# A change to a kernel

A Trainium2 kernel in raw Bass. Each change is traced through the code before it is run; then its result is given, and at the end why.

## The inputs

From the reference program:

~~~python
D_MODEL = 1024
BATCH = 1
SEQ = 256
DEPTH = 2
GRID_W = 64
CTX_LEN = 256
HEAD_DIM = 64
N_HEADS_A = 8
N_KV_A = 2
N_HEADS_B = 8
N_HEADS_C = 8
N_KV_C = 2
MIX_WIDTH = HEAD_DIM * (N_HEADS_A + N_HEADS_B + N_HEADS_C)
Q_BLOCK = 128
NB_ROWS = 8
NB_COLS = 16
WINDOW = 128
ROPE_THETA = 10000.0
EPS = 1e-6
IN_SIZES = (
    N_HEADS_A * HEAD_DIM, N_KV_A * HEAD_DIM, N_KV_A * HEAD_DIM,
    N_HEADS_B * HEAD_DIM, N_HEADS_B * HEAD_DIM, N_HEADS_B * HEAD_DIM,
    N_HEADS_C * HEAD_DIM, N_KV_C * HEAD_DIM, N_KV_C * HEAD_DIM,
    MIX_WIDTH,
)
IN_WIDTH = sum(IN_SIZES)
NSA_HEADS = 8
NSA_KV_GROUPS = 2
NSA_REP = NSA_HEADS // NSA_KV_GROUPS
CMP_LEN = 32
CMP_STRIDE = 16
CMP_HIDDEN = 128
SEL_BLOCK = 64
SEL_TOPK = 16
WINDOW_2 = 512
MOBA_HEADS = 8
MOBA_BLOCK = 256
MOBA_TOPK = 3
D_FF = 2816
NEG = -1e30
TINY = 1e-30
FORCE_BONUS = 1e4
NSA_WIDTH = NSA_HEADS * HEAD_DIM
NSA_KV_WIDTH = NSA_KV_GROUPS * HEAD_DIM
MOBA_WIDTH = MOBA_HEADS * HEAD_DIM
def setup_inputs(seed=0):
    out = dict(first_inputs(seed))
    for name, value in second_inputs(seed + 1).items():
        if name != "x":
            out[name + "_2"] = value
    return out
def setup_inputs(seed=0):
    import zlib
    import numpy as np
    out = dict(_drawn_inputs(seed))
    spreads = {}
    factors = {'q_norm_a': 8.0,
     'k_norm_a': 8.0,
     'rpb_b': 8.0,
     'sink_c': 8.0,
     'ffn1_norm_2': 8.0,
     'mix_norm_2': 8.0,
     'cmpk_pos_2': 8.0,
     'cmpv_pos_2': 12.953,
     'ffn2_norm_2': 8.0,
     'final_norm_2': 31.999}
    for name, (base, spread) in spreads.items():
        noise = np.random.default_rng([zlib.crc32(name.encode()), seed]).standard_normal(out[name].shape)
        drawn = base * np.exp(spread * noise) if base else spread * noise
        out[name] = __import__('jax').numpy.asarray(drawn.astype(out[name].dtype))
    for name, factor in factors.items():
        out[name] = (out[name] * factor).astype(out[name].dtype)
    return out
~~~

## The kernel

This version passes the check below. Parts that the changes do not touch are left out, as marked.

~~~python
from contextlib import ExitStack
from dataclasses import asdict, dataclass
import numpy as np
import concourse.bass as bass
from concourse import mybir
F32 = mybir.dt.float32
F32R = mybir.dt.float32r
ACT = mybir.ActivationFunctionType
ALU = mybir.AluOpType
AX = mybir.AxisListType
P = 128
D = 1024
KT = D // P
T = 256
# ... lines 15 to 23 left out
FF = 2816
FT = FF // P
NCMP = 16
PAN = 2048
PW = 256
NB = PAN // PW
# ... lines 30 to 41 left out
DOWN_PANELS = FT * D // PAN
# ... lines 43 to 81 left out
def block2_stages():
    down = Stage("down1", 0, panels=DOWN_PANELS, steps=4, ticks=DOWN_PANELS + 3)
    return [Stage("norm1", 0, norms=1, xtiles=8), Stage("up1", 0, panels=FT, steps=FT, ticks=FT), down,
            Stage("norm2", 0, norms=1, xtiles=8),
# ... lines 86 to 98 left out
    at = dict.fromkeys(COUNTED, 0)
# ... lines 100 to 110 left out
        s.at = dict(at)
# ... lines 112 to 117 left out
ONE, TWO, START2, PER_LAYER = plan()
# ... lines 119 to 135 left out
PANEL_TICK, STEP_TICK = tick_tables()
# ... lines 137 to 139 left out
def k_x(k):
    return k if k < LAYERS else k - 1
def qkv_places(mixer, j):
    if mixer == "B":
        return [((Q1, K1, V1)[j // 2], (j % 2) * PW, 0, PW)]
    return [(Q1, j * PW, 0, PW)] if j < 2 else [(K1, 0, 0, P), (V1, 0, P, P)]
def bcast(ap, axis, n):
    dims = [list(d) for d in ap.ap]
    return bass.AP(ap.tensor, ap.offset, dims[:axis] + [[0, n]] + dims[axis:])
# ... lines 149 to 155 stand in the diff
assert START2["steps"] % 2 == 0 and PER_LAYER["steps"] % 2 == 0
CONST = {}
_at = 0
for _name, _n in (("ones", P), ("sel", 2), ("eps", 1), ("ident", P), ("tri_le", P), ("tri_ge", P), ("near", 2 * T),
                  ("cos1", TT * HALF), ("sin1", TT * HALF), ("nsin1", TT * HALF),
                  ("cos2", TT * HALF), ("sin2", TT * HALF), ("nsin2", TT * HALF),
# ... lines 162 to 169 left out
SMALL2 = {"n1": (0, 8), "n2": (8, 16), "n3": (16, 24), "pos": (24, 56), "w2k": (56, 120), "w2v": (120, 184)}
# ... lines 171 to 175 left out
def program(nc, ctx, xin, smallg, small1, small2, consts, rpb, weights, out):
    def sb(name, cols, dt=F32):
        return ctx.enter_context(nc.sbuf_tensor(name, [P, cols], dt))
    def sem(name):
        return ctx.enter_context(nc.semaphore(name))
    raw = sb("raw_panels", 2 * PAN)
    whi = sb("panels_hi", 2 * PAN, F32R)
# ... lines 183 to 190 stand in the diff
    kT = sb("kT_split", 2 * 2048, F32R)
    gates = sb("gates", 2048)
    bias = sb("near_bias", 2 * 512)
    cst = sb("consts_sb", NCONST)
    sm1 = sb("small1_sb", LAYERS * NSMALL1)
    sm2all = sb("small2_layers", LAYERS * NSMALL2)
    sm2 = sb("small2_sb", NSMALL2)
    smg = sb("smallg_sb", NSMALLG)
    mod = sb("modulation", LAYERS * 48)
    moda = sb("modulation_scale", LAYERS * 16)
    rs = sb("token_scale", T)
    rcol = sb("token_scale_columns", 2)
    warm = sb("table_scratch", 1)
    stats = sb("softmax_stats", 4 * 8)
# ... lines 205 to 214 left out
    psum = ctx.enter_context(nc.psum_tensor("bank", [P, 8 * 512], F32))
# ... lines 216 to 220 left out
    loaded = [sem(f"panel_loaded{i}") for i in range(2)]
    hi_ready, lo_ready = sem("panel_hi_ready"), sem("panel_lo_ready")
    tick = sem("pe_panel_or_step_done")
    freed = sem("projection_banks_freed")
    c_in = sem("c_in")
    inputs_in = [sem(f"inputs_in{i}") for i in range(4)]
    consts_in, small2_in, bias_in = sem("consts_in"), sem("layer_weights_ready"), sem("bias_in")
    small1_in = sem("small1_in")
    pads_zero = sem("pads_zero")
    sq_ready, sq_used = sem("squares_ready"), sem("squares_summed")
    std_ready, tile_ready = sem("std_ready"), sem("tile_ready_to_round")
    rs_ready, rcol_turned, rcol_ready = sem("token_scale_ready"), sem("token_scale_turned"), sem("token_scale_columns_ready")
    table_in, hid_gated = sem("silu_table_loaded"), sem("hidden_gated")
    xhi_ready, x_split = sem("x_hi_ready"), sem("x_split_ready")
    c_zero, c_silu, xn_ready = sem("c_zero"), sem("c_silu"), sem("x_normed")
    row_out, row_turned = sem("modulation_row_out"), sem("modulation_row_turned")
    mod_cols, mod_ready = sem("mod_columns"), sem("mod_ready")
    hs_sum, hs_std = sem("head_squares_summed"), sem("head_std_ready")
    roped = sem("queries_keys_ready")
    turned, turn_hi, turn_out = sem("turned"), sem("turned_hi"), sem("turned_out")
    scores, negmax, exped, normed = sem("scores"), sem("negmax"), sem("exped"), sem("probs_normed")
    probT, probT_out, pv = sem("probs_turned"), sem("probs_turned_out"), sem("values_added")
# ... lines 243 to 248 stand in the diff
    cm_pe, cm_act, cm_dve = sem("cmp_pe"), sem("cmp_act"), sem("cmp_dve")
    cm_keys = sem("cmp_keys_split")
    x_done = sem("residual_done")
    dve_chain, act_chain = sem("dve_chain"), sem("act_chain")
    stored = sem("stored")
    L = PER_LAYER
    grows = {
        loaded[0]: (16 * L["panels"] // 2, 16), loaded[1]: (16 * L["panels"] // 2, 16),
        hi_ready: (2 * L["panels"], 4), lo_ready: (2 * L["panels"], 4),
        tick: (L["ticks"], 2), freed: (L["steps"], 2),
        sq_ready: (8 * L["norms"], 0), sq_used: (8 * L["norms"], 0), std_ready: (L["norms"], 0),
        rs_ready: (3, 0), rcol_turned: (1, 0), rcol_ready: (1, 0),
        table_in: (FT, 1), hid_gated: (2 * FT, 2), xhi_ready: (8 * L["norms"], 0), x_split: (8 * L["norms"], 0),
        small2_in: (1, 0), turned: (L["turns"], 0), turn_out: (L["turns"], 0), turn_hi: (L["turns"] - 2, 0),
# ... lines 263 to 268 stand in the diff
    }
    class Place:
        layer = None
        turn = None
    def now(s, n):
        if Place.layer is not None:
            n = n + Place.layer * grows[s][0]
        if Place.turn is not None and grows[s][1]:
            n = n + Place.turn * grows[s][1]
        return n
    class Chain:
        def __init__(self, s):
            self.s, self.n = s, 0
        def next(self):
            self.n += 1
            return now(self.s, self.n)
# ... lines 285 to 288 left out
    def step_banks(s):
        return banks[2 * (s % 2)], banks[2 * (s % 2) + 1]
    def raw_of(n, a, b):
        return raw[:, (n % 2) * PAN + a:(n % 2) * PAN + b]
    def x_normed(kt):
        return tok[:, kt * 512:(kt + 1) * 512]
    def tile4(ap, n):
        return ap.rearrange("p (a b) -> p a b", a=n)
# ... lines 297 to 302 stand in the diff
    MOD_COLS = 512 - 4 * ADA_ROWS
    U1 = 8 * 2 * T
    H2 = 8 * T
    @dataclass
    class Unit:
        parts: list
        segs: list
        masks: list
        blocks: list
    @dataclass
    class Step:
        units: list
        copies: list
        adds: list
# ... lines 317 to 328 left out
        steps, pairs = [], []
# ... lines 330 to 493 left out
    def _(act):
        chain = Chain(act_chain)
# ... lines 496 to 536 left out
        def modulate(k, l):
            act.wait_ge(mod_ready, 3)
            for kt in range(KT + 1):
                if kt < KT:
                    buf = gates[:, (kt % 4) * 512:(kt % 4) * 512 + 512]
                    act.wait_ge(tile_ready, 8 * k + kt + 1)
                    for c in range(2):
                        i = kt * 2 + c
                        y = act.activation(buf[:, c * T:(c + 1) * T], buf[:, c * T:(c + 1) * T], ACT.Identity,
                                           scale=moda[:, l * 16 + i:l * 16 + i + 1], bias=mod[:, l * 48 + i:l * 48 + i + 1])
# ... lines 547 to 552 left out
        def norm_hi(weight, tiles):
            for kt in tiles:
                act.activation(act_x(ahi, 2, kt, 0, T), x_of(kt), ACT.Identity,
                               scale=weight[:, kt:kt + 1]).then_inc(xhi_ready, 1)
# ... lines 557 to 559 left out
        def attention(blk, mixer, with_ctx, st):
            steps, pairs = attention_plan(blk, mixer, with_ctx)
            g0, p0 = st.at["groups"], st.at["pairs"]
            for i in range(len(steps) + 4):
                for r, slot in enumerate(ADA_SLOTS[mixer] if st.panels and blk == 1 else ()):
                    n, row = st.at["panels"] + r, ADA_ROW[mixer] + r
                    if i == slot + 1:
# ... lines 567 to 569 left out
                        act.activation(cmpw[:, 0:PW], banks[7][:, 0:PW], ACT.Copy).then_inc(row_out, 1)
# ... lines 571 to 601 left out
                if 0 <= j and steps[j].last:
                    pr = steps[j].pair
                    act.wait_ge(omul, now(omul, p0 + pr + 1))
                    act.activation(u_of(ahi, blk, pairs[pr]), gated(p0 + pr), ACT.Copy).then_inc(uhi, 1)
        def turns(b, top, bottom):
            act.wait_ge(turned, now(turned, b + 1))
            act.activation(*top, ACT.Copy)
            act.activation(*bottom, ACT.Copy).then_inc(turn_out, 1)
        def turns_hi(b, dst, scale=1.0):
            act.wait_ge(turned, now(turned, b + 1))
            act.activation(dst, tile4(turn_bank(b)[:, :], dst.shape[1]), ACT.Copy, scale=scale).then_inc(turn_hi, 1)
# ... lines 613 to 616 left out
        for l in range(LAYERS):
# ... lines 618 to 620 left out
            if wctx:
                st = ONE["ada", l]
                for j in range(ADA_FIRST):
                    s = st.at["steps"] + j
                    begin(s)
                    act.activation(tok[:, ROWS0 + j * PW:ROWS0 + (j + 1) * PW], step_banks(s)[0][:, 0:PW],
                                   ACT.Copy).then_inc(freed, 1)
# ... lines 628 to 634 left out
            else:
                for kt in range(KT):
                    act.wait_ge(freed, ONE["woutC", l - 1].at["steps"] + kt // 2 + 1)
# ... lines 638 to 640 left out
            for m in MIX1:
                def qkv(m):
                    st = ONE["qkv" + m, l]
                    for j in range(st.panels):
# ... lines 645 to 654 left out
                        e.then_inc(freed, 1)
                        if m == "A":
                            act.wait_ge(hs_sum, 3 * l + j + 1)
                            h = head_stats(j, wctx)
                            act.activation(h, h, ACT.Sqrt, scale=1.0 / HD, bias=eps).then_inc(hs_std, 1)
# ... lines 660 to 663 left out
                def gate(m):
                    st = ONE["gate" + m, l]
                    for j in range(2):
# ... lines 667 to 673 left out
                        e.then_inc(freed, 1)
# ... lines 675 to 694 left out
        for kt in range(KT):
            act.wait_ge(freed, ONE["woutC", LAYERS - 1].at["steps"] + kt // 2 + 1)
            square(START2["norms"] - 1, 2, kt)
        root(START2["norms"] - 1, 2)
        with act.Fori(0, LAYERS) as layer:
            Place.layer = layer
            def small(name):
                a, b = SMALL2[name]
                return sm2[:, a:b]
            def up(st, first_hidden):
                s0, n0 = st.at["steps"], st.at["panels"]
                with act.Fori(0, FT // 2) as turn:
                    Place.turn = turn
                    act.activation(warm[:, :], eps, ACT.Silu).then_inc(table_in, 1)
                    act.wait_ge(table_in, now(table_in, first_hidden // 2 + 1))
# ... lines 710 to 730 stand in the diff
            norm_hi(small("n1"), range(KT))
            norm_root(TWO["norm1"].at["norms"])
            up(TWO["up1"], 0)
            down(TWO["down1"], small("n2"))
            norm_root(TWO["norm2"].at["norms"])
# ... lines 736 to 740 left out
            act.activation(rcol[:, :], banks[7][:, T:T + 4:2], ACT.Copy).then_inc(rcol_ready, 1)
            act.wait_ge(rcol_ready, now(rcol_ready, 1))
            for tt in range(TT):
                e = act.activation(tok[:, KC2 + tt * PW:KC2 + (tt + 1) * PW], step_banks(s)[0][:, tt * PW:(tt + 1) * PW],
                                   ACT.Identity, scale=rcol[:, tt:tt + 1])
            e.then_inc(freed, 1)
            def tokens(name, j):
# ... lines 748 to 752 left out
                for tt in range(TT):
                    scale = rcol[:, tt:tt + 1]
# ... lines 755 to 759 left out
                    elif name == "nsa_kv":
                        dst = tok[:, KS2:KS2 + 1024].rearrange("p (c t w) -> p c t w", c=2, t=2)
                        e = act.activation(dst[:, :, tt, j * P:(j + 1) * P], tile4(bk[:, tt, :], 2), ACT.Identity,
                                           scale=scale)
# ... lines 764 to 766 left out
                e.then_inc(freed, 1)
# ... lines 768 to 770 left out
            for tt in range(TT):
                src = tile4(turn_bank(b)[:, :], 4)
# ... lines 773 to 778 left out
            act.activation(ahi[:, H2:H2 + 1024], work[:, 0:1024], ACT.Copy).then_inc(cm_act, 1)
            tokens("nsa_q", 1)
            st = TWO["nsa_kv"]
            for j in range(2):
# ... lines 783 to 786 left out
                dst, src = glu[:, 0:32], step_banks(s)[0][:, 0:32]
                if j == 1:
                    dst = glu[:, 32:32 + P].rearrange("p (g r c) -> p g r c", g=2, r=4)
                    src = bcast(src.rearrange("p (g c) -> p g c", g=2), 2, 4)
                act.activation(dst, src, ACT.Gelu_apprx_tanh).then_inc(freed, 1)
# ... lines 792 to 794 left out
            act.activation(kct[0:32, 0:HD], banks[7][0:32, 0:HD], ACT.Copy).then_inc(cm_act, 1)
# ... lines 796 to 805 left out
            act.activation(cmp_keys_part(0, 1), cmp_keys_from(1), ACT.Copy).then_inc(cm_act, 1)
# ... lines 807 to 812 left out
            act.activation(pcT, banks[7][:, 0:T], ACT.Copy).then_inc(cm_act, 1)
# ... lines 814 to 822 left out
            st = TWO["merge"]
            for j in range(4):
# ... lines 825 to 827 left out
                    act.activation(g, g, ACT.Sigmoid).then_inc(merge_gate, 1)
                round_half(st.at["panels"] + j + 2, 0)
                act.wait_ge(merged, now(merged, st.at["merges"] + j + 1))
                act.activation(ahi[:, H2 + 2048 + j * 512:H2 + 2048 + (j + 1) * 512],
                               work[:, (j % 2) * 1024 + 512:(j % 2) * 1024 + 1024], ACT.Copy).then_inc(mhi_ready, 1)
# ... lines 833 to 838 stand in the diff
                round_half(st.at["panels"] + j + 2, 1)
            norm_root(TWO["norm3"].at["norms"])
            up(TWO["up2"], FT)
            down(TWO["down2"])
            Place.layer = None
        act.wait_ge(x_done, OUT_DONE - 1)
        for kt in range(KT):
            square(START2["norms"] + LAYERS * PER_LAYER["norms"], 2, kt)
        root(START2["norms"] + LAYERS * PER_LAYER["norms"], 2)
    @block.vector
    def _(dve):
        chain = Chain(dve_chain)
# ... lines 851 to 861 left out
        def begin(s):
            dve.wait_ge(tick, now(tick, STEP_TICK[s]))
            dve.wait_ge(freed, now(freed, s))
        def inverse(k, blk):
# ... lines 866 to 868 left out
            dve.wait_ge(dve_chain, chain.next())
# ... lines 870 to 875 left out
        def modulate(k):
            inv = inverse(k, 1)
            for i in range(KT + 4):
                if i >= 4:
                    kt = i - 4
                    dve.wait_ge(xhi_ready, 8 * k + kt + 1)
                    dve.tensor_tensor(act_x(alo, 1, kt, 0, 512), gates[:, (kt % 4) * 512:(kt % 4) * 512 + 512],
                                      act_x(ahi, 1, kt, 0, 512).bitcast(F32), ALU.subtract).then_inc(x_split, 1)
                if i < KT:
                    if i >= 4:
                        dve.wait_ge(x_split, 8 * k + i - 3)
                    dve.tensor_tensor(gates[:, (i % 4) * 512:(i % 4) * 512 + 512], x_of(i, 0, 512), inv,
                                      ALU.mult).then_inc(tile_ready, 1)
        def modulate_first(k, n):
# ... lines 890 to 897 left out
            for i in range(KT + 2):
                if i < KT:
                    half = x_normed(i)[:, T:2 * T]
                    dve.tensor_scalar(half, half, moda[:, i * 2 + 1:i * 2 + 2], mod[:, i * 2 + 1:i * 2 + 2], ALU.mult,
                                      ALU.add).then_inc(tile_ready, 1)
                if i >= 2:
                    dve.wait_ge(xhi_ready, 8 * k + i - 1)
                    dve.tensor_tensor(act_x(alo, 1, i - 2, 0, 512), x_normed(i - 2), act_x(ahi, 1, i - 2, 0, 512).bitcast(F32),
                                      ALU.subtract).then_inc(x_split, 1)
                if i in (2, 3, 6, 7):
                    split_half(n + i // 5, i % 2)
        def modulation(l, a, b, cols, k):
            dve.wait_ge(mod_cols, k)
            m = mod[:, l * 48 + 2 * a:l * 48 + 2 * b].rearrange("p (t c) -> p t c", c=2)
            add, weight = (sm1[:, l * NSMALL1 + SMALL1[x][0]:l * NSMALL1 + SMALL1[x][1]] for x in ("ada_b", "norm_w"))
# ... lines 913 to 918 left out
            dve.wait_ge(dve_chain, chain.next())
            dve.scalar_tensor_tensor(moda[:, l * 16:(l + 1) * 16].rearrange("p (t c) -> p t c", c=2), m[:, 8:16, :], 1.0,
                                     bcast(weight, 2, 2), ALU.add, ALU.mult).then_inc(mod_ready, 1)
        def turns_lo(b, k, hi, lo, scale=1.0):
# ... lines 923 to 925 left out
        def attention(blk, mixer, with_ctx, st):
            steps, pairs = attention_plan(blk, mixer, with_ctx)
            g0, p0 = st.at["groups"], st.at["pairs"]
            for i in range(len(steps) + 5):
                for r, slot in enumerate(GATE_SLOTS if blk == 2 else ()):
                    n = st.at["panels"] + r
                    if i == slot + 1:
                        if r == 0:
                            dve.wait_ge(rs_ready, now(rs_ready, 2))
                        dve.wait_ge(tick, now(tick, PANEL_TICK[n]))
                        dve.tensor_tensor(merge_gate_place(r), tile4(banks[7][:, :], 2), bcast(rs[:, :], 1, 2),
                                          ALU.mult).then_inc(merge_scaled, 1)
# ... lines 938 to 948 left out
                for e in range(2 if i < len(steps) else 0):
# ... lines 950 to 952 left out
                    bank = score_bank(u)
                    for c, w, mask, *step in un.masks:
                        if isinstance(mask, tuple):
# ... lines 956 to 958 left out
                            dve.tensor_tensor(bank[:, c:c + w], bank[:, c:c + w], mk, ALU.add).then_inc(bias_used, 1)
                            dve.wait_ge(bias_used, 2 * nb + mask[2] + 1)
                        elif not step:
                            dve.tensor_tensor(bank[:, c:c + w], bank[:, c:c + w], mask, ALU.add).then_inc(dve_chain, 1)
                            dve.wait_ge(dve_chain, chain.next())
                        else:
                            one = bank[:, c:c + w]
                            dst = bass.AP(one.tensor, one.offset, [list(one.ap[0]), [step[0], 2], [1, w]])
                            dve.tensor_tensor(dst, dst, bcast(mask, 1, 2), ALU.add).then_inc(dve_chain, 1)
                            dve.wait_ge(dve_chain, chain.next())
# ... lines 969 to 974 left out
                    else:
                        src = bank[:, 0:w] if ns == 1 else tile4(bank, 2)[:, :, 0:w]
# ... lines 977 to 1025 left out
        def norm_scale(k):
            dve.wait_ge(std_ready, now(std_ready, k + 1))
            dve.reciprocal(rs[:, :], rs[:, :]).then_inc(rs_ready, 1)
        def rope(src, dst, heads, cos, sin, nsin, rows=P, dup=False):
# ... lines 1030 to 1035 left out
            dve.tensor_tensor(t2[:, :, 1, :], x[:, :, 0, :], bcast(sin, 1, heads), ALU.mult).then_inc(dve_chain, 1)
            dve.wait_ge(dve_chain, chain.next())
            a, b = work[0:rows, 0:heads * HD], work[0:rows, 512:512 + heads * HD]
            if not dup:
                dve.tensor_tensor(dst, a, b, ALU.add).then_inc(dve_chain, 1)
                dve.wait_ge(dve_chain, chain.next())
            else:
                d = dst.rearrange("p (h e f) -> p h e f", h=heads, e=2)
                a, b = (v.rearrange("p (h f) -> p h f", h=heads) for v in (a, b))
                dve.tensor_tensor(d[:, :, 0, :], a, b, ALU.add).then_inc(dve_chain, 1)
                dve.wait_ge(dve_chain, chain.next())
                dve.tensor_tensor(d[:, :, 1, :], a, b, ALU.add).then_inc(dve_chain, 1)
                dve.wait_ge(dve_chain, chain.next())
        dve.memset(csil[:, :], 0.0).then_inc(c_zero, 1)
        for l in range(LAYERS):
# ... lines 1051 to 1053 left out
            def small(name):
                a, b = SMALL1[name]
                return sm1[:, s1 + a:s1 + b]
# ... lines 1057 to 1064 left out
            def head_norm(j):
# ... lines 1066 to 1068 left out
                dve.tensor_tensor(sq.rearrange("p (t w) -> p t w", t=tiles), x, x, ALU.mult).then_inc(dve_chain, 1)
                dve.wait_ge(dve_chain, chain.next())
# ... lines 1071 to 1073 left out
                dve.wait_ge(dve_chain, chain.next())
                x4 = x.rearrange("p t (h f) -> p t h f", h=heads)
                dve.tensor_tensor(x4, x4, bcast(tile4(h, tiles), 3, HD), ALU.mult).then_inc(dve_chain, 1)
                dve.wait_ge(dve_chain, chain.next())
                w = small("qn" if j < 2 else "kn")
                dve.tensor_tensor(x4, x4, bcast(bcast(w, 1, heads), 1, tiles), ALU.mult).then_inc(dve_chain, 1)
                dve.wait_ge(dve_chain, chain.next())
            def rotate(j):
                for tt in range(4 if j == 2 else 2):
# ... lines 1083 to 1091 left out
                    else:
                        dve.tensor_copy(kd.rearrange("p (h e f) -> p h e f", h=2, e=2),
                                        bcast(k.rearrange("p (h f) -> p h f", h=2), 2, 2)).then_inc(dve_chain, 1)
                        dve.wait_ge(dve_chain, chain.next())
                if j == 2:
                    dve.sem_inc(roped, 1)
            def qkv(m):
                st = ONE["qkv" + m, l]
                for j in range(st.panels):
                    split_panel(st.at["panels"] + j + 2)
                    if m != "B":
                        dve.wait_ge(freed, st.at["steps"] + j + 1)
# ... lines 1104 to 1110 left out
            def wout(m):
                st = ONE["wout" + m, l]
                for j in range(2):
                    for c in range(2):
# ... lines 1115 to 1118 left out
                        for e in range(2):
                            kt = 4 * j + 2 * c + e
                            bank = step_banks(s)[e]
# ... lines 1122 to 1125 left out
                        o.then_inc(freed, 1)
# ... lines 1127 to 1150 left out
            dve.wait_ge(freed, ONE["woutC", l].at["steps"] + 4)
            dve.sem_inc(x_done, 1)
        closing_norm(START2["norms"] - 1, smg[:, 0:8])
        assert chain.n == DVE_START2, chain.n
        with dve.Fori(0, LAYERS) as layer:
            Place.layer = layer
            def small(name):
                a, b = SMALL2[name]
                return sm2[:, a:b]
            dve.tensor_copy(sm2[:, :], sm2all[:, bass.ds(layer * NSMALL2, NSMALL2)]).then_inc(small2_in, 1)
            dve.wait_ge(small2_in, now(small2_in, 1))
            def up(st, first_hidden, scales):
                n0, s0 = st.at["panels"], st.at["steps"]
                with dve.Fori(0, FT // 2) as turn:
                    Place.turn = turn
# ... lines 1166 to 1175 stand in the diff
                        split_half(n + 2, 1)
                        dve.wait_ge(hhi_ready, now(hhi_ready, a + 1))
# ... lines 1178 to 1187 stand in the diff
                        split_panel(st.at["panels"] + n + 2)
                        n += 1
                    if j and k is not None:
# ... lines 1191 to 1197 stand in the diff
                split_half(st.at["panels"] + n + 2, 0)
                if k is not None:
                    norm_lo(k, weight, 3)
                split_half(st.at["panels"] + n + 2, 1)
                dve.wait_ge(freed, now(freed, st.at["steps"] + 4))
                dve.sem_inc(x_done, 1)
            dve.wait_ge(x_done, now(x_done, X_DONE2))
            norm_squares(0)
            for j in range(4):
                if j < 3:
                    norm_squares(j + 1)
# ... lines 1209 to 1215 stand in the diff
                if what == "nsa":
                    q = tok[:, Q2 + tt * 512:Q2 + (tt + 1) * 512]
                    rope(q, q, 8, *tabs)
                    rope(tok[:, KS2 + tt * 256:KS2 + (tt + 1) * 256], work[:, 1024 + tt * 512:1024 + (tt + 1) * 512], 4,
                         *tabs, dup=True)
# ... lines 1221 to 1225 left out
            dve.wait_ge(freed, now(freed, st.at["steps"] + 1))
            for tt in range(TT):
                kd = work[:, 1024 + tt * 512:1024 + (tt + 1) * 512].rearrange("p (k e f) -> p k e f", k=4, e=2)
# ... lines 1229 to 1235 left out
            for kg in range(4):
                base = gates[:, kg * 272:kg * 272 + 256]
                src = bass.AP(base.tensor, base.offset, [base.ap[0], [16, NCMP], [2, 16]])
# ... lines 1239 to 1268 left out
            dve.wait_ge(freed, now(freed, s0 + 2))
# ... lines 1270 to 1273 left out
            dve.tensor_tensor(cmpw[:, :].rearrange("p (q h c) -> p q h c", q=2, h=NH),
                              banks[7][:, 0:256].rearrange("p (q h c) -> p q h c", q=2, h=NH),
                              bcast(tile4(const("cmp_add"), 2), 2, NH), ALU.add).then_inc(dve_chain, 1)
            dve.wait_ge(dve_chain, chain.next())
            heads = cmpw[:, :].rearrange("p (a c) -> p a c", c=NCMP)
            dve.reduce_max(cstat[:, 0:16], heads, AX.X, negate=True).then_inc(dve_chain, 1)
            dve.wait_ge(dve_chain, chain.next())
            dve.tensor_tensor(heads, heads, bcast(cstat[:, 0:16], 2, NCMP), ALU.add).then_inc(cm_dve, 1)
            dve.wait_ge(freed, now(freed, s0 + 4))
# ... lines 1283 to 1287 left out
            dve.tensor_tensor(w4, w4, keep, ALU.mult).then_inc(dve_chain, 1)
            dve.wait_ge(dve_chain, chain.next())
            dve.reduce_sum(cstat[:, 0:16], heads, AX.X).then_inc(dve_chain, 1)
            dve.wait_ge(dve_chain, chain.next())
            dve.tensor_scalar(cstat[:, 0:16], cstat[:, 0:16], TINY, None, ALU.max).then_inc(dve_chain, 1)
            dve.wait_ge(dve_chain, chain.next())
            dve.reciprocal(cstat[:, 0:16], cstat[:, 0:16]).then_inc(dve_chain, 1)
            dve.wait_ge(dve_chain, chain.next())
            g0 = tile4(gT[:, :], 2).rearrange("p q (h b) -> p q h b", b=3)[:, :, :, 0]
            dve.tensor_tensor(tile4(cstat[:, 0:16], 2), tile4(cstat[:, 0:16], 2), g0, ALU.mult).then_inc(dve_chain, 1)
            dve.wait_ge(dve_chain, chain.next())
# ... lines 1299 to 1301 left out
            dve.tensor_tensor(heads, heads, bcast(cstat[:, 0:16], 2, NCMP), ALU.mult).then_inc(cm_dve, 1)
# ... lines 1303 to 1312 left out
            for j in range(4):
# ... lines 1314 to 1317 left out
                m2 = work[:, (j % 2) * 1024 + 512:(j % 2) * 1024 + 1024]
                for branch, m in enumerate((m1, m2)):
                    o = dve.tensor_tensor(tile4(m, 2), tile4(step_banks(s)[branch][:, :], 2), merge_gate_place(2 * j + branch),
                                          ALU.mult)
                o.then_inc(freed, 1)
                dve.wait_ge(freed, now(freed, s + 1))
                dve.tensor_tensor(m2, m2, m1, ALU.add).then_inc(merged, 1)
                split_half(st.at["panels"] + j + 2, 0)
                dve.wait_ge(mhi_ready, now(mhi_ready, st.at["merges"] + j + 1))
                dve.tensor_tensor(alo[:, H2 + 2048 + j * 512:H2 + 2048 + (j + 1) * 512], m2,
                                  ahi[:, H2 + 2048 + j * 512:H2 + 2048 + (j + 1) * 512].bitcast(F32),
                                  ALU.subtract).then_inc(m_split, 1)
                split_half(st.at["panels"] + j + 2, 1)
            st = TWO["out"]
# ... lines 1332 to 1338 stand in the diff
                norm_lo(TWO["norm3"].at["norms"], small("n3"), j)
                split_half(st.at["panels"] + j + 2, 1)
            dve.wait_ge(freed, now(freed, st.at["steps"] + 4))
# ... lines 1342 to 1348 stand in the diff
        closing_norm(START2["norms"] + LAYERS * PER_LAYER["norms"], smg[:, 8:16])
    @block.tensor
    def _(pe):
        Place.layer = Place.turn = None
        def mm3(dst, whi_, wlo_, xhi_, xlo_, start, stop):
# ... lines 1354 to 1359 stand in the diff
            if s - 1 >= 1:
                pe.wait_ge(freed, now(freed, s - 1))
        def wblock(n, b, c0=0, c1=PW):
            return slot_hi(n, b * PW + c0, b * PW + c1), slot_lo(n, b * PW + c0, b * PW + c1)
        def feature_major(n, dst, m, rhs, blocks=range(NB), inputs=None):
            bl = list(blocks)
            for b in bl:
                need(n, b // 4)
                if inputs is not None:
                    pe.wait_ge(inputs[0], now(inputs[0], inputs[1] + b // inputs[2] + 1))
# ... lines 1370 to 1375 stand in the diff
                need(n, kt // 4)
                if inputs is not None:
                    pe.wait_ge(x_split, now(x_split, inputs + kt + 1))
                wh, wl = wblock(n, kt, 0, width)
                xh, xl = (act_x(x, blk, kt, tt * P, (tt + 1) * P) for x in (ahi, alo))
                o = mm3(dst, xh, xl, wh, wl, kt == 0, kt == KT - 1)
            return o
        def sum_square(k, blk, kt):
# ... lines 1384 to 1387 left out
            pe.matmul(banks[7][:, 0:w], ones, work[:, (kt % 2) * 512:(kt % 2) * 512 + w],
                      start=kt == 0, stop=kt == KT - 1).then_inc(sq_used, 1)
        def ada_panel(n, bank):
# ... lines 1391 to 1396 left out
            o.then_inc(tick, 1)
# ... lines 1398 to 1415 left out
        def attention(blk, mixer, with_ctx, st, after):
            steps, pairs = attention_plan(blk, mixer, with_ctx)
            g0, p0 = st.at["groups"], st.at["pairs"]
            pe.wait_ge(freed, now(freed, after))
            for i in range(len(steps) + 3):
                if i < len(steps):
# ... lines 1422 to 1425 left out
                    for k in range(len(units[0].parts)):
                        for a, b in ((0, 0), (0, 1), (1, 0)):
                            for e in range(2):
                                q, keys, c, w = units[e].parts[k]
                                o = pe.matmul(score_bank(2 * g + e)[:, c:c + w], q[a], keys[b], start=a + b == 0, stop=a == 1,
                                              skip_group_check=True)
                                if a == 1 and k == len(units[0].parts) - 1:
                                    o.then_inc(scores, 1)
                for r, slot in enumerate(GATE_SLOTS if blk == 2 else ()):
                    if i == slot:
# ... lines 1436 to 1440 left out
                        o.then_inc(tick, 1)
# ... lines 1442 to 1464 left out
                if 0 <= j < len(steps):
# ... lines 1466 to 1469 left out
                    if step.cmp:
                        pr = pairs[step.pair][0]
                        pe.matmul(out_bank[:, 0:T], vblk[:, pr * P:(pr + 1) * P], pcT, start=True, stop=False,
                                  skip_group_check=True)
# ... lines 1474 to 1480 left out
        for l in range(LAYERS):
# ... lines 1482 to 1485 left out
            if wctx:
# ... lines 1487 to 1489 left out
                for j in range(ADA_FIRST + 1):
# ... lines 1491 to 1497 left out
                    if j > 0:
                        pe.wait_ge(freed, now(freed, s))
# ... lines 1500 to 1508 left out
            def qkv(m):
                st = ONE["qkv" + m, l]
                for j in range(st.panels):
# ... lines 1512 to 1515 left out
                    if m == "A" and j == 0:
                        for kt in range(KT):
                            need(n, kt // 4)
                            pe.wait_ge(x_split, 8 * k + kt + 1)
                            wh, wl = wblock(n, kt)
                            for tt, d in enumerate(dst):
                                xh, xl = (act_x(x, 1, kt, tt * P, (tt + 1) * P) for x in (ahi, alo))
# ... lines 1523 to 1526 left out
                    o.then_inc(tick, 1)
            def gate(m):
                st = ONE["gate" + m, l]
                for j in range(2):
# ... lines 1531 to 1535 left out
                    o.then_inc(tick, 1)
            def wout(m):
# ... lines 1538 to 1540 left out
                for j in range(2):
                    n = st.at["panels"] + j
                    for c in range(2):
# ... lines 1544 to 1552 left out
                        o.then_inc(tick, 1)
            for m in MIX1:
# ... lines 1555 to 1560 left out
                pe.wait_ge(freed, now(freed, ONE["qkv" + m, l].at["steps"] + ONE["qkv" + m, l].steps))
# ... lines 1562 to 1585 left out
        for kt in range(KT):
            sum_square(START2["norms"] - 1, 2, kt)
        with pe.Fori(0, LAYERS) as layer:
            Place.layer = layer
            def small(name):
                a, b = SMALL2[name]
                return sm2[:, a:b]
            def up(st, k):
                n0, s0 = st.at["panels"], st.at["steps"]
                with pe.Fori(0, FT // 2) as turn_:
                    Place.turn = turn_
                    for j in range(2):
# ... lines 1598 to 1606 stand in the diff
                for blkno in range(FT * D // PW):
                    n, b = st.at["panels"] + blkno // NB, blkno % NB
                    j, kt = blkno // FT, blkno % FT
                    s = st.at["steps"] + j
                    need(n, b // 4)
                    if kt == 0:
# ... lines 1613 to 1622 stand in the diff
                        norm_sums(k, (2 * j - 2, 2 * j - 1))
                if k is not None:
                    norm_sums(k, (6, 7))
            norm_sums(TWO["norm1"].at["norms"], range(KT))
            up(TWO["up1"], TWO["norm1"].at["norms"])
            down(TWO["down1"], 0, TWO["norm2"].at["norms"])
            def tok_panels(name, width=PW, which=None):
                st = TWO[name]
                for j in range(st.panels) if which is None else (which,):
                    n, s = st.at["panels"] + j, st.at["steps"] + j
                    take(s)
                    inputs = 8 * k_x(TWO["norm2"].at["norms"]) if name == "cmp_kv" else None
                    for tt in range(TT):
                        o = token_major(n, step_banks(s)[0][:, tt * PW:tt * PW + width], 2, tt, width,
                                        inputs if tt == 0 else None)
                    o.then_inc(tick, 1)
# ... lines 1639 to 1652 left out
            for j in range(2):
# ... lines 1654 to 1663 left out
                o.then_inc(tick, 1)
            tok_panels("moba_qkv", which=0)
            pe.wait_ge(freed, now(freed, st.at["steps"] + 4))
            pe.matmul(banks[7][0:32, 0:HD], glu[:, 0:32], small("w2k"), start=True, stop=True).then_inc(cm_pe, 1)
# ... lines 1668 to 1690 left out
            pe.matmul(banks[7][:, 256:256 + HD], glu[:, 32:32 + P], small("w2v"), start=True, stop=True,
                      skip_group_check=True).then_inc(cm_pe, 1)
# ... lines 1693 to 1710 left out
            for j in range(4):
                n, s = st.at["panels"] + j, st.at["steps"] + j
                take(s)
                for branch in range(2):
                    for e in range(2):
                        o = feature_major(n, step_banks(s)[branch][:, e * T:(e + 1) * T], e,
                                          lambda b: tuple(x[:, H2 + b * T:H2 + (b + 1) * T] for x in (ahi, alo)),
                                          range(4 * branch, 4 * branch + 4))
                o.then_inc(tick, 1)
            st = TWO["out"]
            for j in range(4):
# ... lines 1722 to 1730 stand in the diff
            norm_sums(TWO["norm3"].at["norms"], (6, 7))
            up(TWO["up2"], TWO["norm3"].at["norms"])
            down(TWO["down2"], FT)
            Place.layer = None
        for kt in range(KT):
            sum_square(START2["norms"] + LAYERS * PER_LAYER["norms"], 2, kt)
# ... lines 1737 to 1750 left out
    at = {"A": (0, hb, 0), "B": (768, 1280, 1), "C": (2304, 2816, 2)}
# ... lines 1752 to 1889 left out
    both = np.concatenate([a["x"][0].T.reshape(KT, P, T), a["ctx"][0].T.reshape(KT, P, T)], 2)
# ... lines 1891 to 1901 left out
~~~

## The check

Each version is built for the chip and then run in the instruction-level simulator with its race detector on. The run must end, and the outputs must be finite and agree with the reference within bounds. A version can fail by a data race, a semaphore race, a deadlock, NaN or inf, wrong values, a read of memory that it has not written, or a refusal by the build. The simulator fills memory that was never written with NaN and refuses most reads of bytes that still belong to an earlier tile.

## Change 1, to the kernel above

~~~diff
--- before.py
+++ after.py
@@ -149,7 +149,7 @@
 ROPED2 = 2 * LAYERS
 X_DONE2 = LAYERS + 1
 OUT_DONE = X_DONE2 + 3 * LAYERS + 1
-DVE_START2, DVE_LAYER = 325, 92
+DVE_START2, DVE_LAYER = 325, 104
 PANELS = START2["panels"] + LAYERS * PER_LAYER["panels"]
 SPARE = 2
 assert START2["panels"] % 2 == 0 and PER_LAYER["panels"] % 2 == 0
@@ -183,8 +183,8 @@
     wlo = sb("panels_lo", 2 * PAN, F32R)
     xT = sb("xT", KT * 2 * T)
     NACT = 2048 + FT * T
-    ahi = sb("acts_hi", NACT, F32R)
-    alo = sb("acts_lo", NACT, F32R)
+    acts = sb("acts", 2 * NACT, F32R)
+    ahi, alo = acts[:, 0:NACT], acts[:, NACT:2 * NACT]
     tok = sb("token_major", 3 * 2048)
     work = sb("work", 2560)
     qT = sb("qT_split", 2 * 2048, F32R)
@@ -243,6 +243,8 @@
     omul, uhi, usplit = sem("heads_gated"), sem("u_hi_ready"), sem("u_split_ready")
     biased = sem("near_bias_masked")
     bias_used = sem("near_bias_used")
+    rest_out, scaled = sem("up_rest_out"), sem("gate_up_scaled")
+    rest2_out = sem("residual_rest_out")
     silu_ready, hhi_ready, hid_split = sem("silu_ready"), sem("hid_hi"), sem("hidden_split")
     merge_scaled, merge_gate = sem("merge_gate_scaled"), sem("merge_gate_ready")
     merged, mhi_ready, m_split = sem("merged"), sem("merged_hi"), sem("merged_split")
@@ -263,6 +265,7 @@
         scores: (L["units"], 0), negmax: (L["units"], 0), exped: (L["units"], 0), normed: (L["units"], 0),
         probT: (L["groups"], 0), probT_out: (L["groups"], 0), pv: (L["groups"], 0),
         omul: (L["pairs"], 0), uhi: (L["pairs"], 0), usplit: (L["pairs"], 0), roped: (3, 0),
+        rest_out: (2 * FT, 2), scaled: (2 * FT, 2), rest2_out: (12, 0),
         silu_ready: (2 * FT, 2), hhi_ready: (2 * FT, 2), hid_split: (2 * FT, 2),
         merge_scaled: (8, 0), merge_gate: (8, 0), merged: (L["merges"], 0), mhi_ready: (L["merges"], 0), m_split: (L["merges"], 0),
         cm_pe: (5, 0), cm_act: (5, 0), cm_dve: (5, 0), cm_keys: (1, 0), x_done: (3, 0), dve_chain: (DVE_LAYER, 0),
@@ -297,6 +300,14 @@
     def x_of(kt, t0=0, t1=T):
         return xT[:, kt * 2 * T + t0:kt * 2 * T + t1]
     XW = {1: 2 * T, 2: T}
+    def with_rest(hi):
+        return bass.AP(hi.tensor, hi.offset, [list(hi.ap[0]), [NACT, 2], [1, T]])
+    def step_main(s):
+        return psum[:, 1024 * (s % 2):1024 * (s % 2) + 1024].rearrange("p (c t) -> p c t", c=2)[:, :, 0:T]
+    def step_rest(s):
+        return psum[:, 1024 * (s % 2):1024 * (s % 2) + 1024].rearrange("p (c t) -> p c t", c=2)[:, :, T:2 * T]
+    def up_rest(j):
+        return work[:, 1024 + (j % 2) * 512:1536 + (j % 2) * 512]
     def act_x(part, blk, kt, t0, t1):
         return part[:, kt * XW[blk] + t0:kt * XW[blk] + t1]
     ROWS0 = 4096
@@ -710,21 +721,30 @@
                     for j in range(2):
                         n, s, a = n0 + j, s0 + j, first_hidden + j
                         gu = work[:, (j % 2) * 512:(j % 2) * 512 + 512]
+                        act.wait_ge(tick, now(tick, STEP_TICK[s]))
+                        act.wait_ge(freed, now(freed, s - 1))
+                        act.activation(tile4(up_rest(j), 2), step_rest(s), ACT.Copy).then_inc(rest_out, 1)
                         round_half(n + 2, 0)
-                        act.wait_ge(freed, now(freed, s + 1))
+                        act.wait_ge(scaled, now(scaled, a + 1))
                         act.activation(gu[:, 0:T], gu[:, 0:T], ACT.Silu).then_inc(silu_ready, 1)
                         round_half(n + 2, 1)
                         act.wait_ge(hid_gated, now(hid_gated, a + 1))
                         dst = ahi[:, H2:H2 + FT * T].rearrange("p (f t) -> p f t", f=FT)[:, 2 * turn + j, :]
                         act.activation(dst, gu[:, T:2 * T], ACT.Copy).then_inc(hhi_ready, 1)
                     Place.turn = None
+            def residual_rest(s, factor):
+                act.wait_ge(tick, now(tick, STEP_TICK[s]))
+                act.wait_ge(freed, now(freed, s))
+                act.activation(tile4(work[:, 2048:2560], 2), step_rest(s), ACT.Copy, scale=factor).then_inc(rest2_out, 1)
             def down(st, next_weight=None):
                 for n in range(DOWN_PANELS):
                     round_half(st.at["panels"] + n + 2, 0)
                     for j, e in enumerate(DOWN_STEP_ENDS):
-                        if next_weight is not None and (e - 1) // NB == n:
-                            act.wait_ge(freed, now(freed, st.at["steps"] + j + 1))
-                            norm_hi(next_weight, (2 * j, 2 * j + 1))
+                        if (e - 1) // NB == n:
+                            residual_rest(st.at["steps"] + j, 0.5)
+                            if next_weight is not None:
+                                act.wait_ge(freed, now(freed, st.at["steps"] + j + 1))
+                                norm_hi(next_weight, (2 * j, 2 * j + 1))
                     round_half(st.at["panels"] + n + 2, 1)
             act.wait_ge(x_done, now(x_done, X_DONE2))
             act.wait_ge(small2_in, now(small2_in, 1))
@@ -833,6 +853,7 @@
                 round_half(st.at["panels"] + j + 2, 1)
             st = TWO["out"]
             for j in range(4):
+                residual_rest(st.at["steps"] + j, 1.0)
                 round_half(st.at["panels"] + j + 2, 0)
                 act.wait_ge(freed, now(freed, st.at["steps"] + j + 1))
                 norm_hi(small("n3"), (2 * j, 2 * j + 1))
@@ -1166,10 +1187,11 @@
                     for j in range(2):
                         n, s, a = n0 + j, s0 + j, first_hidden + j
                         gu = work[:, (j % 2) * 512:(j % 2) * 512 + 512]
+                        dve.wait_ge(rest_out, now(rest_out, a + 1))
+                        dve.tensor_tensor(tile4(gu, 2), step_main(s), tile4(up_rest(j), 2), ALU.add).then_inc(freed, 1)
                         dve.wait_ge(rs_ready, now(rs_ready, scales))
-                        dve.wait_ge(tick, now(tick, STEP_TICK[s]))
-                        dve.tensor_tensor(tile4(gu, 2), tile4(step_banks(s)[0][:, :], 2), bcast(rs[:, :], 1, 2),
-                                          ALU.mult).then_inc(freed, 1)
+                        dve.wait_ge(freed, now(freed, s + 1))
+                        dve.tensor_tensor(tile4(gu, 2), tile4(gu, 2), bcast(rs[:, :], 1, 2), ALU.mult).then_inc(scaled, 1)
                         split_half(n + 2, 0)
                         dve.wait_ge(silu_ready, now(silu_ready, a + 1))
                         dve.tensor_tensor(gu[:, T:2 * T], gu[:, T:2 * T], gu[:, 0:T], ALU.mult).then_inc(hid_gated, 1)
@@ -1178,10 +1200,13 @@
                         f = [x[:, H2:H2 + FT * T].rearrange("p (f t) -> p f t", f=FT)[:, 2 * turn + j, :] for x in (ahi, alo)]
                         dve.tensor_tensor(f[1], gu[:, T:2 * T], f[0].bitcast(F32), ALU.subtract).then_inc(hid_split, 1)
                     Place.turn = None
-            def residual(s, kt, factor, src):
+            def residual(s, kt, factor, rest):
                 x = xT[:, :].rearrange("p (k t) -> p k t", k=KT)[:, kt:kt + 2, 0:T]
-                return dve.scalar_tensor_tensor(x, tile4(src[:, :], 2), factor, x, ALU.mult, ALU.add)
-            def down(st, k=None, weight=None):
+                dve.scalar_tensor_tensor(x, step_main(s), factor, x, ALU.mult, ALU.add).then_inc(dve_chain, 1)
+                dve.wait_ge(rest2_out, now(rest2_out, rest))
+                dve.wait_ge(dve_chain, chain.next())
+                return dve.tensor_tensor(x, x, tile4(work[:, 2048:2560], 2), ALU.add)
+            def down(st, rests, k=None, weight=None):
                 n = 0
                 for j in range(4):
                     while (n + 1) * NB < DOWN_STEP_ENDS[j]:
@@ -1191,7 +1216,7 @@
                         norm_lo(k, weight, j - 1)
                     s = st.at["steps"] + j
                     begin(s)
-                    residual(s, 2 * j, 0.5, step_banks(s)[0]).then_inc(freed, 1)
+                    residual(s, 2 * j, 0.5, rests + j + 1).then_inc(freed, 1)
                     if k is not None:
                         dve.wait_ge(freed, now(freed, s + 1))
                         norm_squares(j)
@@ -1209,7 +1234,7 @@
                 norm_lo(TWO["norm1"].at["norms"], small("n1"), j)
             norm_scale(TWO["norm1"].at["norms"])
             up(TWO["up1"], 0, 1)
-            down(TWO["down1"], TWO["norm2"].at["norms"], small("n2"))
+            down(TWO["down1"], 0, TWO["norm2"].at["norms"], small("n2"))
             norm_scale(TWO["norm2"].at["norms"])
             def rotate(tt, what):
                 tabs = [const(x)[:, tt * HALF:(tt + 1) * HALF] for x in ("cos2", "sin2", "nsin2")]
@@ -1332,7 +1357,7 @@
             for j in range(4):
                 s = st.at["steps"] + j
                 begin(s)
-                residual(s, 2 * j, 1.0, step_banks(s)[0]).then_inc(freed, 1)
+                residual(s, 2 * j, 1.0, 4 + j + 1).then_inc(freed, 1)
                 dve.wait_ge(freed, now(freed, s + 1))
                 norm_squares(j)
                 split_half(st.at["panels"] + j + 2, 0)
@@ -1342,7 +1367,7 @@
             dve.sem_inc(x_done, 1)
             norm_scale(TWO["norm3"].at["norms"])
             up(TWO["up2"], FT, 3)
-            down(TWO["down2"])
+            down(TWO["down2"], 8)
             assert chain.n == DVE_START2 + DVE_LAYER, chain.n
             Place.layer = None
         chain.n = DVE_START2 + LAYERS * DVE_LAYER
@@ -1354,6 +1379,9 @@
             pe.matmul(dst, whi_, xhi_, start=start, stop=False, skip_group_check=True)
             pe.matmul(dst, whi_, xlo_, start=False, stop=False, skip_group_check=True)
             return pe.matmul(dst, wlo_, xhi_, start=False, stop=stop, skip_group_check=True)
+        def mm2(bank, whi_, wlo_, xhi_, start, stop):
+            pe.matmul(bank.rearrange("p (c t) -> p c t", c=2), whi_, with_rest(xhi_), start=start, stop=False, skip_group_check=True)
+            return pe.matmul(bank[:, 0:T], wlo_, xhi_, start=False, stop=stop, skip_group_check=True)
         def need(n, half):
             pe.wait_ge(lo_ready, now(lo_ready, 2 * split_index(n) + half + 1))
         def take(s):
@@ -1370,6 +1398,14 @@
                 wh, wl = wblock(n, b, m * P, (m + 1) * P)
                 xh, xl = rhs(b)
                 o = mm3(dst, wh, wl, xh, xl, b == bl[0], b == bl[-1])
+            return o
+        def feature_major_rest(n, bank, m, rhs, inputs=None):
+            for b in range(NB):
+                need(n, b // 4)
+                if inputs is not None:
+                    pe.wait_ge(inputs[0], now(inputs[0], inputs[1] + b // inputs[2] + 1))
+                wh, wl = wblock(n, b, m * P, (m + 1) * P)
+                o = mm2(bank, wh, wl, rhs(b), b == 0, b == NB - 1)
             return o
         def token_major(n, dst, blk, tt, width=PW, inputs=None):
             for kt in range(KT):
@@ -1598,9 +1634,8 @@
                         n, s = n0 + j, s0 + j
                         take(s)
                         for c in range(2):
-                            o = feature_major(n, step_banks(s)[0][:, c * T:(c + 1) * T], c,
-                                              lambda b: (act_x(ahi, 2, b, 0, T), act_x(alo, 2, b, 0, T)),
-                                              inputs=(x_split, 8 * k_x(k), 1) if j == 0 and c == 0 else None)
+                            o = feature_major_rest(n, step_banks(s)[c], c, lambda b: act_x(ahi, 2, b, 0, T),
+                                                   inputs=(x_split, 8 * k_x(k), 1) if j == 0 and c == 0 else None)
                         o.then_inc(tick, 1)
                     Place.turn = None
             def down(st, first_hidden, k=None):
@@ -1613,10 +1648,9 @@
                         take(s)
                     if j == 0:
                         pe.wait_ge(hid_split, now(hid_split, first_hidden + kt + 1))
-                    xh, xl = (x[:, H2 + kt * T:H2 + (kt + 1) * T] for x in (ahi, alo))
                     for c in range(2):
                         wh, wl = wblock(n, b, c * P, (c + 1) * P)
-                        o = mm3(step_banks(s)[0][:, c * T:(c + 1) * T], wh, wl, xh, xl, kt == 0 and c == 0, kt == FT - 1)
+                        o = mm2(step_banks(s)[c], wh, wl, ahi[:, H2 + kt * T:H2 + (kt + 1) * T], kt == 0, kt == FT - 1)
                     if b == NB - 1 or kt == FT - 1:
                         o.then_inc(tick, 1)
                     if k is not None and j and kt == FT - 1:
@@ -1722,9 +1756,8 @@
                 n, s = st.at["panels"] + j, st.at["steps"] + j
                 take(s)
                 for e in range(2):
-                    o = feature_major(n, step_banks(s)[0][:, e * T:(e + 1) * T], e,
-                                      lambda b: tuple(x[:, H2 + 2048 + b * T:H2 + 2048 + (b + 1) * T] for x in (ahi, alo)),
-                                      inputs=(m_split, TWO["merge"].at["merges"], 2) if j == 0 and e == 0 else None)
+                    o = feature_major_rest(n, step_banks(s)[e], e, lambda b: ahi[:, H2 + 2048 + b * T:H2 + 2048 + (b + 1) * T],
+                                           inputs=(m_split, TWO["merge"].at["merges"], 2) if j == 0 and e == 0 else None)
                 o.then_inc(tick, 1)
                 if j:
                     norm_sums(TWO["norm3"].at["norms"], (2 * j - 2, 2 * j - 1))
~~~

### Trace

1. The diff in order.
- `DVE_LAYER` goes from 92 to 104.
- `ahi` and `alo` become halves of one tensor `acts`, `NACT` columns apart. NACT = 2048 + 22*256 = 7680 and the total bytes are unchanged.
- New semaphores: `rest_out`, `scaled` (44 per layer, 2 per turn) and `rest2_out` (12 per layer).
- New views: `with_rest`, `step_main`, `step_rest` over the two banks of a step, and `up_rest` in `work[:, 1024:2048]`.
- ACT `up`: copies the rest columns and then waits `scaled`.
- ACT `residual_rest`: copies rest columns to `work[:, 2048:2560]`, called in both `down` stages and in `out`.
- DVE `up`: adds main and rest, then multiplies by `rs`. DVE `residual`: two instructions.
- PE: `mm2` and `feature_major_rest` replace `mm3` in up, down and out, using banks 2*(s%2) and 2*(s%2)+1.

2. Chain count. `residual` adds one `dve_chain` increment and one `chain.next()`. It is traced 4 times in down1, 4 in out and 4 in down2, so 12 are added and 92 + 12 = 104. The end-of-layer assertion agrees.

3. `mm2` arithmetic. The moving operand is `[[NACT, 2], [1, T]]` from an `ahi` slice, so its second row of 256 starts 7680 columns on, at the same place in `alo`. The output has 2*256 = 512 fp32, one full bank. Columns 0:256 get whi*xhi and 256:512 get whi*xlo. The second matmul adds wlo*xhi into 0:256. For b=0, start=True clears the bank and writes all 512 columns; the second, start=False, adds. At b=7, or kt=21 in down, stop is set only on the main columns; the Trainium skill's PSUM page says the last flag has no effect. In down the old start condition was `kt == 0 and c == 0`, because both c shared a bank. Now c=0 and c=1 have separate banks, so `kt == 0` is right for each. The three products are complete.

4. Are the `alo` bytes written before PE reads them? Up waits `x_split`, incremented by the subtract into `alo`. Down waits `hid_split` for each kt at j=0. Out waits `m_split` at merges + b//2 + 1, and each merge covers 512 columns, two b. All three increments come from the `alo` write, itself after the `ahi` write. Closed.

5. `up` with numbers. For j=0, step s, ACT waits the tick of s and `freed` >= s-1, then writes `work[:, 1024:1536]`. Its last reader was the DVE add of step s-2, which brought `freed` to s-1. On the first turn, the squares or merge values in `work` were consumed before PE work that precedes this tick. DVE waits `rest_out` a+1, reads `step_main`, writes `gu` and increments `freed`. ACT has finished with both banks by then. DVE next waits `freed` s+1 before rereading `gu`, and increments `scaled`; ACT waits `scaled` before Silu. For a=0 the values are 1, 1, 1; for turn 5, j=1 they are 12; for turn 10, j=1 they are 22. Up2 starts from 22 and ends at 44. The grows entries match.

6. Does ACT's earlier tick wait close a cycle? PE needs panel n split and `freed` s-1 for step s, both made in earlier iterations. ACT needs that tick before it rounds panel n+2. DVE splits n+2 after that. No cycle appears. In down, the steps end at blocks 22, 44, 66 and 88, panels 2, 5, 8 and 10. ACT calls `residual_rest` once in each, and DVE has by then split only panels that ACT rounded earlier. In out, ACT does its rest copy before rounding j+2, and DVE needs that rounding only after the residual. No cycle there either.

7. `residual_rest` buffer. The ACT write to `work[:, 2048:2560]` waits `freed` >= s, so the DVE addition of step s-1 has read the previous rest. DVE waits `rest2_out` at rests+j+1: 1..4, 5..8 and 9..12. The copy scale 0.5 matches `factor` in down, and 1.0 matches it in out. The values are right.

8. Who touches the PSUM banks in a residual step? Take out, j=0, with s even. PE increments the tick after finishing banks 0 and 1. ACT executes:
`act.wait_ge(tick, now(tick, STEP_TICK[s]))`
`act.wait_ge(freed, now(freed, s))`
`act.activation(tile4(work[:, 2048:2560], 2), step_rest(s), ACT.Copy, scale=factor)`
This reads columns 256:512 of banks 0 and 1 on all 128 partitions. DVE executes `begin(s)`, which is the same two waits, and then:
`dve.scalar_tensor_tensor(x, step_main(s), factor, x, ALU.mult, ALU.add)`
This reads columns 0:256 of the same banks 0 and 1. The wait `dve.wait_ge(rest2_out, ...)` stands after this instruction.

9. Does anything else order them? ACT waits on nothing that this DVE read increments: `freed` s counts the previous step, and this step's increment is on the second DVE instruction. DVE waits on nothing from the ACT copy until its first instruction has been issued. Before j=0 of out, ACT has other rounding and DVE its last split, neither of which depends on the other's residual read. The same tick releases both, and each read streams 512 elements per partition. Overlap is therefore the expected schedule. The pattern repeats at s odd on banks 2 and 3, and in down1 and down2. There ACT first rounds half of panel n+2, which may shift the time but sets no order.

10. Do disjoint columns and two reads make it harmless? The Trainium skill's PSUM page says that two engines on one bank and 32-partition quadrant at once raise a collision, ScalarE read with VectorE read included, at different addresses too. It says the hardware does not arbitrate and the readers mostly get wrong data. The old version had only DVE reading this bank after the tick. In `up`, the `rest_out` wait comes before the `step_main` read, so that path is ordered; here it comes one instruction too late. The earliest instance is down1, j=0 of layer 0.

11. Remaining operands. Each DVE instruction has at most one PSUM input; ACT reads PSUM and writes SBUF. Between the two residual instructions, `x` is ordered by `dve_chain`. PE reuses the banks only after `freed` from the second instruction, which follows `rest2_out`. The definitions of `banks` and of `norm_squares` are left out; the printed PE read of squares uses only `work[:, 0:1024]`, away from the rest buffer.

12. Weighing. Counts, values and liveness close. The one open access is the unordered ACT and DVE reading of the same two banks in each residual step, a PSUM bank conflict expected first in down1. The remaining uncertainty is whether the detector reports a pair that only reads. The forecast is a failure by an unordered bank access.

Verdict before the run: it fails with a data race (chance of passing: 36 in 100).

### Result

The version failed with a data race.

~~~text
PsumBankConflict: PSUM bank conflict (core 0): Activation READ(bank) and the earlier DVE READ(bank) both use PSUM bank 0, partitions 0-31, and nothing orders them: the earlier instruction is DVE instruction #1156 and engine Activation is only synchronized with DVE instructions through #1153.
Prior Instruction I-4883 : DVE TensorScalarPtr wait:S[projection_banks_freed]>=R[DVE_tmp_4880] out=[dt.float32@xT_set:[[4096, 128], [512, 2], [1, 256]]] in=[dt.float32@bank_set:[[4096, 128], [512, 2], [1, 256]], 0.5, dt.float32@xT_set:[[4096, 128], [512, 2], [1, 256]]] op0=AluOpType.mult reverse0=False op1=AluOpType.add reverse1=False apply_transpose=False is_tensor_scalar_addr=False is_scalar_tensor_tensor=True is_tensor_tensor_scan=False negate_second_output=False  update:S[dve_chain]++1
Current Instruction I-1726 : ACT Activation wait:S[projection_banks_freed]>=R[Activation_tmp_1723] out=[dt.float32@work_set+2048:[[2560, 128], [1, 512]]] in=[dt.float32@bank_set+256:[[4096, 128], [512, 2], [1, 256]], 0, 0.5, 0] func=ActivationFunctionType.Copy  update:S[residual_rest_out]++1
~~~

## Trying a fix

Steps 8 to 10 found it. DVE #1156 is the `step_main(s)` read, and Activation, synchronized only through #1153, runs `residual_rest` on bank 0 with factor 0.5. The `rest2_out` wait must precede the first residual read; `up` already orders its pair so, and all three stages share this helper.

~~~diff
--- before.py
+++ after.py
@@ -1203,6 +1203,6 @@
             def residual(s, kt, factor, rest):
                 x = xT[:, :].rearrange("p (k t) -> p k t", k=KT)[:, kt:kt + 2, 0:T]
+                dve.wait_ge(rest2_out, now(rest2_out, rest))
                 dve.scalar_tensor_tensor(x, step_main(s), factor, x, ALU.mult, ALU.add).then_inc(dve_chain, 1)
-                dve.wait_ge(rest2_out, now(rest2_out, rest))
                 dve.wait_ge(dve_chain, chain.next())
                 return dve.tensor_tensor(x, x, tile4(work[:, 2048:2560], 2), ALU.add)
~~~

The ACT copy now completes before DVE reads the same banks, and the next ACT copy waits for `freed` from the second residual instruction. Counts stay 12 and 104. The wait already stood before that `freed` increment, and ACT needs only earlier steps to reach it, so no cycle is added. The remaining risk is a fault beyond down1 hidden by this stop, such as a left-out user of `work[:, 2048:2560]`. Chance of passing: 86 in 100.

The patched version passed the check.

The run confirms that waiting for `rest2_out` before the first residual read ends the report and exposes no further fault; the patched version was not run on a chip. The patch cures the fault and gives up the overlap of the ACT copy with DVE's main read. The forecast's "ACT needs only earlier steps to reach it" is too narrow: ACT also waits for `STEP_TICK[s]`, PE's tick of the same step. No other printed place needs mending.

## Why change 1 failed

The rule, in the message and on the Trainium skill's PSUM page, is that two engines may not use one bank and quadrant unordered, reads and disjoint columns included. The page measured a ScalarE read with a VectorE read raising the collision and mostly returning wrong data, so a chip would be harmed when the reads overlap. Before the change DVE alone read these banks in a residual step, after PE's tick.

The trace in hindsight. The trace's forecast was right, by the real cause. Steps 8 and 9 decided it, and step 10 supplied the rule.

Recounted: 12 added chain increments give 104, and the step ends fall in panels 2, 5, 8 and 10.

The result settles step 12's doubt: the detector does report a pair that only reads. The patched version's pass supports the closures on counts, values and liveness in the simulator. Step 5's statement about earlier uses of `work` and step 7's reuse of the rest buffer lean partly on left-out lines.

To carry over. When a change makes a second engine access a PSUM bank, check that in each 32-partition quadrant that both use, the first access of the engine that goes second waits for the completion of the other's last access, even if both only read and their columns are disjoint; a wait placed after that first access does not order it.
